# Retention layer followed by stick-breaking attention, with Strassen-Winograd block products

A Trainium2 kernel in Tile, and a series of changes to it. Each change is traced through the code, then its result is given.

The kernel treats 1,024 tokens as two halves of 512 (`HT`) and forms its projections as block products in seven numbered units, each block multiplied by three float32r matmuls on high and low parts, as in `mm3`. `run` lists the matmul chunks of each unit, and `merge` places side steps (statistics, transposes, attention heads) after chunks of the main list. Every operation is first recorded; `Plan` then orders the records with a cost model and `rec.emit(order)` issues them on the engines. SBUF tiles share slot groups such as "b" with 28 slots and "f" with 25, and the PSUM tags "ma", "mb", "z" and "o" have 2 banks each. A read depends on the writes recorded before it, so the recorded order of steps decides what a read may see.

## The inputs

The reference program's inputs, by name, type and shape:

~~~text
x: float32 [1, 1024, 1024]
ret_norm_pre: float32 [1, 1024]
ret_w_in: float32 [1, 1024, 6144]
ret_w_out: float32 [1, 2048, 1024]
ret_norm_post: float32 [1, 1024]
kv_norm: float32 [1024]
w_kv: float32 [1024, 3072]
sb_norm_pre: float32 [1, 1024]
sb_w_in: float32 [1, 1024, 3072]
sb_w_out: float32 [1, 2048, 1024]
sb_norm_post: float32 [1, 1024]
~~~

## The kernel

This version passes the check below. Parts that the changes do not touch are left out, as marked.

~~~python
import math
from contextlib import ExitStack
import numpy as np
import concourse.bass as bass
import concourse.tile as tile
from concourse import mybir
from concourse._compat import with_exitstack
F32 = mybir.dt.float32
F32R = mybir.dt.float32r
AF = mybir.ActivationFunctionType
ALU = mybir.AluOpType
D = 1024
SEQ = 1024
HT = 512
NH = 4
QK = 256
VD = 512
NPAIR = 4
EPS = 1e-6
GAMMA = [math.exp(math.log1p(-(2.0 ** (-5.0 - h)))) for h in range(NH)]
SKEW = 2
LEAD = 2
QSCALE = 1.0 / math.sqrt(128.0)
G_PRE, G_POST, G_KV, G_SB, G_SBPOST = range(5)
PEE, ACTE, DVEE, POOLE, SPE = range(5)
ENGINES = ("tensor", "scalar", "vector", "gpsimd", "sync")
LAG = {(PEE, ACTE): 37, (PEE, DVEE): 38, (PEE, SPE): 31, (PEE, POOLE): 60,
# ... lines 28 to 31 left out
OVERLAP = (0, 100, 80, 45, 0)
DMA_SPARE = 300.0
DMA_QUEUE = 2000.0
DMA_TIME = 4000.0
PE_AHEAD = 100
class Tile:
# ... lines 38 to 45 left out
    def ap(self):
        if self.real is None:
            kw = dict(tag=self.tag, bufs=self.bufs) if self.bufs else {}
            self.real = self.pool.tile(self.shape, self.dt, name=self.name, **kw)
        return self.real
class View:
# ... lines 52 to 60 left out
    def unsqueeze(self, n):
        return self._to(("unsqueeze", (n,), {}), np.expand_dims(self.cells, n))
    def broadcast_to(self, shape):
        return self._to(("broadcast_to", (shape,), {}), self.cells)
    def rearrange(self, how, **kw):
# ... lines 66 to 79 left out
    def mask(self):
# ... lines 81 to 86 left out
        return m
    def size(self):
        return self.cells.size
    def ap(self):
# ... lines 91 to 107 left out
def _real(x):
    return x.ap() if isinstance(x, View) else x
class Op:
    pass
class Recorder:
# ... lines 113 to 146 left out
    def cost(self, o, out, ins):
# ... lines 148 to 156 left out
        if e == PEE:
            fp = ins[0].tile.dt == F32 and m == "transpose"
            w = (id(ins[0].tile), ins[0].chain) if m == "matmul" else (id(ins[0].tile), 0)
            key = (ins[0].tile.name, int(ins[0].cells.flat[0]))
            new, self.last_weights = key != self.last_weights, key
            if m == "transpose":
                pace = 109 if fp else 62
            elif ins[0].tile.dt == F32:
                pace = 224 if n == 1 else 1.6 * n
            else:
                pace = n * 0.4434 if n >= 256 else max(n * 0.4434, 112 if new else 57)
            o.step, o.took = pace, pace + 162
            return
        if e == ACTE:
            base = 171 + 0.833 * n if psum else 212 + 0.805 * n
            o.took = base + (80 if small == 1 else 180 if small else 0)
        elif e == DVEE:
            if m == "tensor_tensor_scan":
                o.took, o.port = 225 + 2.0 * n, True
            elif m in ("tensor_tensor", "scalar_tensor_tensor"):
                two = sum(1 for x in ins if x.size() > 4) > 1
                o.port = two and not psum
                o.took = (208 if m[0] == "s" and not psum else 147) + 1.046 * n
            elif m == "bn_stats":
                o.took = 692
            else:
                o.took = 140 + 1.05 * n
        else:
            o.port = True
            if m == "affine_select":
                o.took = 180 + 0.89 * n
            elif kw.get("op") == ALU.pow or ALU.pow in o.args:
                o.took = 390 + 160 * n
            else:
                o.took = 186 + 2.16 * n
        o.step = o.took - OVERLAP[e]
    def emit(self, order):
        for o in order:
# ... lines 195 to 237 left out
class Plan:
# ... lines 239 to 262 left out
    def limits(self, when, end):
# ... lines 264 to 272 left out
        return late
    def run(self, late, look=True):
        ops = self.ops
        n = len(ops)
# ... lines 277 to 308 left out
        def best(e):
            if e == PEE:
                c = None
                for i in pe[:PE_AHEAD]:
                    if need[i]:
                        continue
                    r = possible(i)
                    if r is None:
                        continue
                    r = max(r, free[e])
                    if c is None or r < c[0] - 30:
                        c = (r, i)
                    if r < free[e] + 30:
                        break
                return c
            c = []
            begin = max(free[e], server - DMA_QUEUE) if e == SPE else free[e]
            for i in waiting[e]:
                r = possible(i)
                if r is not None:
                    c.append((max(r, begin), late[i], i))
            if not c:
                return None
            t0 = min(c)[0]
            t, l, i = min((x for x in c if x[0] <= t0 + 30), key=lambda x: (x[1], x[2]))
            if look:
                step = 385 if e == SPE else ops[i].step
                for x in c:
                    if t < x[0] < t + step and x[1] < l and x[1] < t + step:
                        if l > x[0] + (385 if e == SPE else ops[x[2]].step):
                            t, l, i = x
                            step = 385 if e == SPE else ops[i].step
            return t, i
# ... lines 342 to 387 left out
    def best(self, rounds=3):
        ops = self.ops
        when, t = [0.0] * len(ops), 6000.0
        for o in ops:
            if o.engine == PEE:
                when[o.i] = t
                t += o.step
        found = None
        for _ in range(rounds):
            late = self.limits(when, t + 9000.0)
            order, start, end = self.run(late)
            if found is None or max(end) < found[0]:
                found = (max(end), [ops[i] for i in order], start)
            for o in ops:
                if o.engine == PEE:
                    when[o.i] = start[o.i]
                    t = start[o.i]
        return found
@with_exitstack
def trunk(ctx, tc, xT, wts, gains, trig, ident_in, cols, grow_in, out):
    nc = rec = Recorder(tc.nc)
    sb = ctx.enter_context(tc.tile_pool(name="sb", bufs=1))
    ps = ctx.enter_context(tc.tile_pool(name="ps", bufs=1, space=bass.MemoryType.PSUM))
    dr = ctx.enter_context(tc.tile_pool(name="dr", bufs=1, space=bass.MemoryType.DRAM))
    BUFS = dict(b=28, f=25, w=7, small=24, col=8, ma=2, mb=2, z=2, o=2)
    GROUP = dict(xh="b", v="b", A="b", AT="b", S="b", ko="b", sgn="b", sc0="b", sc1="b", sc2="f", sc3="f", raw="b", wraw="f", f2="f",
                 sg="f", vo="f", tab="f", acc="f", qk="w", oT="w", whl="w", op="w", on="w")
    cnt = [0]
    def S(tag, shape, dt=F32):
        cnt[0] += 1
        group = GROUP.get(tag, tag)
        return rec.tile(sb, [128] + list(shape), dt, f"{tag}{cnt[0]}", tag=group, bufs=BUFS[group])
    def PS(tag):
        cnt[0] += 1
        return rec.tile(ps, [128, 512], F32, f"p{tag}{cnt[0]}", tag=tag, bufs=BUFS[tag], psum=True)
    def DRAM(name, dt):
        return rec.tile(dr, [128, 1024], dt, name, dram=True)
    def hl(tag):
        return S(tag, [2, 512], F32R)
    def f32(ap):
        return ap.bitcast(F32)
    def dma(dst, src, eng=nc.sync):
        eng.dma_start(dst.bitcast(F32), src.bitcast(F32))
    V, A_, G, MM = nc.vector, nc.scalar, nc.gpsimd, nc.tensor.matmul
    gn = rec.tile(sb, [128, 48], F32, "gn")
    dma(gn[:, 0:40], gains)
    cc = rec.tile(sb, [128, 32], F32, "cc")
    ncc = rec.tile(sb, [128, 16], F32, "ncc")
    mhalf = rec.tile(sb, [128, 8], F32, "mhalf")
    V.memset(mhalf[:], -0.5)
    warm = rec.tile(sb, [128, 8], F32, "warm")
    A_.activation(warm[:], mhalf[:], AF.Sigmoid)
    ident = rec.tile(sb, [128, 128], F32, "ident")
    identr = rec.tile(sb, [128, 128], F32R, "identr")
    onesr = rec.tile(sb, [128, 128], F32R, "onesr")
    ones = rec.tile(sb, [128, 128], F32, "ones")
# ... lines 444 to 454 left out
    def gcol(which, c):
        return gn[:, which * 8 + c:which * 8 + c + 1]
    def mm3(p, lh, ll, rh, rl, start, stop, goes_on=False):
        kw = dict(skip_group_check=True) if goes_on else {}
        MM(p, lh, rh, start=start, stop=False, **kw)
        MM(p, lh, rl, start=False, stop=False, **kw)
        MM(p, ll, rh, start=False, stop=stop, **kw)
    class Chunks(list):
        def __init__(self, chunks, pre=None):
            super().__init__(chunks)
            self.pre = pre
# ... lines 466 to 474 left out
    def ahead(n, make):
        box = {}
        def get(u):
            if u < n and u not in box:
                box[u] = make(u)
            return box.get(u)
        return get
    def merge(main, *sides, nxt=None):
        done = [0] * len(sides)
        for i, m in enumerate(main):
            if nxt and nxt.pre and i == len(main) - 2:
                nxt.pre()
            m()
            for k, (steps, lead, tail) in enumerate(sides):
                n = len(main) - lead - tail
                upto = min(len(steps), len(steps) * max(0, i + 1 - lead) // n)
                while done[k] < upto:
                    steps[done[k]]()
                    done[k] += 1
    def sumsq(acc, src, c, eng):
        if not acc:
            acc.append(S("acc", [512]))
            A_.activation(acc[0][:], src, AF.Square)
        else:
            t = S("f2", [512])
            A_.activation(t[:], src, AF.Square)
            eng.tensor_tensor(acc[0][:], acc[0][:], t[:], ALU.add)
    def rstd_col(acc):
        p = PS("z")
        for b in range(4):
            MM(p[:, b:b + 1], acc[:, 128 * b:128 * b + 128], ones[:, 0:1], start=True, stop=True)
        ms = S("small", [4])
        V.tensor_scalar(ms[:], p[:, 0:4], 1.0 / D, EPS, ALU.mult, ALU.add)
        col = S("col", [4])
        G.tensor_tensor(col[:], ms[:], mhalf[:, 0:4], ALU.pow)
        return col
    def diag(col):
        d = hl("sgn")
        for b in range(4):
            n = slice(128 * b, 128 * b + 128)
            V.tensor_scalar(d[:, 0, n], ident[:], col[:, b:b + 1], None, ALU.mult)
            V.scalar_tensor_tensor(d[:, 1, n], ident[:], col[:, b:b + 1], f32(d[:, 0, n]), ALU.mult, ALU.subtract)
        return d
    def short_row(col):
        d = S("sgn", [512])
        for b in range(4):
            n = slice(128 * b, 128 * b + 128)
            if b % 2:
                A_.activation(d[:, n], ident[:], AF.Copy, scale=col[:, b:b + 1])
            else:
                V.tensor_scalar(d[:, n], ident[:], col[:, b:b + 1], None, ALU.mult)
        return d
    def psum_row(d):
        p = PS("z")
        MM(p[:], ones[:], d[:], start=True, stop=True)
        return p
    def keep_row(d):
        p = PS("z")
        for l in range(2):
            MM(p[:], onesr[:], d[:, l, :], start=l == 0, stop=l == 1)
        row = S("acc", [512])
        A_.activation(row[:], p[:], AF.Copy)
        return row
    def split(dst, src, scale=None):
        if scale is None:
            A_.activation(dst[0], src, AF.Copy)
            V.tensor_tensor(dst[1], src, f32(dst[0]), ALU.subtract)
        else:
            A_.activation(dst[0], src, AF.Copy, scale=scale)
            V.scalar_tensor_tensor(dst[1], src, scale, f32(dst[0]), ALU.mult, ALU.subtract)
    def flat(x):
        return x[:, :, :].rearrange("p a b -> p (a b)")
# ... lines 547 to 549 left out
    av_d = [[[rec.tile(dr, [128, 512], F32, f"av{t}{h}{b}", dram=True) for b in range(4)] for h in range(NH)] for t in range(2)]
    aqk_d = [[[rec.tile(dr, [128, 512], F32, f"aqk{t}{h}{n}", dram=True) for n in range(4)] for h in range(NH)] for t in range(2)]
    ag_d = [[[rec.tile(dr, [128, 512], F32, f"ag{t}{h}{b}", dram=True) for b in range(4)] for h in range(NH)] for t in range(2)]
# ... lines 553 to 555 left out
    g_d = [[[rec.tile(dr, [128, 512], F32, f"g{t}{p}{f}", dram=True) for f in range(4)] for p in range(NPAIR)] for t in range(2)]
    class Ctx:
        pass
    def a_prep():
        X = Ctx()
        X.op = {n: [None] * 4 for n in range(1, 8)}
        X.u = {7: [None] * 4, 2: [None] * 4}
        X.raw = [[None] * 4, [None] * 4]
        X.acc, X.col, X.d, X.row = [None, None], [None, None], [None, None], [None, None]
        X.cos, X.sin, X.big = [None, None], [None, None], {}
        def tables():
            for t in range(2):
                X.cos[t], X.sin[t] = S("tab", [512]), S("tab", [512])
                dma(X.cos[t][:], trig[0, :, HT * t:HT * t + HT])
                dma(X.sin[t][:], trig[1, :, HT * t:HT * t + HT])
        def hi_lo(x, src, scale=None):
            split((x[:, 0, :], x[:, 1, :]), src, scale)
        def big(n, i, tag):
            if i % 2 == 0:
                X.big[n] = S(tag, [2, 2, 512], F32R)
            return X.big[n][:, i % 2]
        def load(t, i, parts=(1, 0)):
            if X.raw[t][i] is None:
                X.raw[t][i] = S("S", [2, 512])
            raw = X.raw[t][i]
            for c in parts:
                k = 128 * (i + 4 * c)
                for o, w in ((0, 128), (128, 384)) if t and i == 0 and c else ((0, 512),):
                    dma(raw[:, c, o:o + w], xT[k:k + 128, HT * t + o:HT * t + o + w])
        def unnormed(t, i):
            raw, g0, g1 = X.raw[t][i], gcol(G_PRE, i), gcol(G_PRE, 4 + i)
            if t:
# ... lines 588 to 590 left out
                else:
                    for n in (slice(0, 128), slice(128, 512)):
                        split((x[:, 0, n], x[:, 1, n]), raw[:, 1, n], g1)
            else:
                x = X.u[7][i] = big(7, i, "qk")
                f = S("f2", [512])
                A_.activation(f[:], raw[:, 0], AF.Copy, scale=g0)
                V.scalar_tensor_tensor(f[:], raw[:, 1], g1, f[:], ALU.mult, ALU.subtract)
                hi_lo(x, f[:])
        def squares(t, i):
            raw = X.raw[t][i]
            if i == 0:
                X.acc[t] = S("acc", [512])
            for c in range(2):
                if i == 0 and c == 0:
                    A_.activation(X.acc[t][:], raw[:, c], AF.Square)
                else:
                    f = S("f2", [512])
                    A_.activation(f[:], raw[:, c], AF.Square)
                    V.tensor_tensor(X.acc[t][:], X.acc[t][:], f[:], ALU.add)
        def col(t):
            X.col[t] = rstd_col(X.acc[t])
        def dia(t):
            X.d[t] = diag(X.col[t])
        def row(t):
            X.row[t] = keep_row(X.d[t])
        def normed(t, i):
            raw = X.raw[t][i]
            for c in range(2):
                V.scalar_tensor_tensor(raw[:, c], raw[:, c], gcol(G_PRE, i + 4 * c), X.row[t][:], ALU.mult, ALU.mult)
        def op1(i):
            normed(1, i)
            x = X.op[1][i] = hl("xh")
            hi_lo(x, X.raw[1][i][:, 0])
        def op56(i):
# ... lines 626 to 628 left out
            t6 = S("f2", [512])
            V.tensor_tensor(t5[:], b[:, 0], a[:, 0], ALU.subtract)
            V.scalar_tensor_tensor(t6[:], t5[:], -1.0, a[:, 1], ALU.mult, ALU.subtract)
            V.scalar_tensor_tensor(b[:, 0], t6[:], -1.0, b[:, 1], ALU.mult, ALU.subtract)
            x = X.op[6][i] = hl("xh")
            hi_lo(x, t6[:])
            x = X.op[5][i] = big(5, i, "qk")
            hi_lo(x, t5[:])
        def op34(i):
            a, b = X.raw[0][i], X.raw[1][i]
            x = X.op[3][i] = hl("xh")
            hi_lo(x, a[:, 1])
            x = X.op[4][i] = hl("xh")
            hi_lo(x, b[:, 0])
        def op27(i):
            a, b = X.raw[0][i], X.raw[1][i]
            V.tensor_tensor(a[:, 0], a[:, 1], a[:, 0], ALU.subtract)
            x = X.op[7][i] = hl("xh")
            hi_lo(x, a[:, 0])
            x = X.op[2][i] = big(2, i, "oT")
            hi_lo(x, b[:, 1])
        X.load, X.unnormed, X.squares, X.tables = load, unnormed, squares, tables
        X.stat = [[lambda f=f, t=t: f(t) for f in (col, dia, row)] for t in range(2)]
        X.late = [lambda f=f, i=i: f(i) for f in (op56, op34, op27) for i in range(4)]
        X.op1 = [lambda i=i: op1(i) for i in range(4)]
        return X
    def rope(x1, x2, cos, sin):
        t1, t2, t3, t4 = [S("f2", [512]) for _ in range(4)]
        V.tensor_tensor(t1[:], x1[:], cos[:], ALU.mult)
        V.tensor_tensor(t3[:], x1[:], sin[:], ALU.mult)
        V.tensor_tensor(t2[:], x2[:], sin[:], ALU.mult)
        V.tensor_tensor(t4[:], x2[:], cos[:], ALU.mult)
        G.tensor_tensor(t1[:], t1[:], t2[:], ALU.subtract)
        G.tensor_tensor(t3[:], t3[:], t4[:], ALU.add)
        return t1, t3
    class AHead:
        def __init__(self, t, h):
            self.t, self.h = t, h
        def fetch(self):
            x, h = [], self.h
            for n in range(4):
                raw = S("f2", [512])
                dma(raw[:], aqk_d[self.t][h][n][:])
                x.append(hl("ko"))
                split((x[n][:, 0, :], x[n][:, 1, :]), raw[:], None if h < 2 else -1.0)
            self.q, self.k = x[:2], x[2:]
# ... lines 675 to 684 left out
        def scores(self):
            self.fetch()
            q, k = self.q, self.k
            self.sc, self.kn = [], []
            def kt(tb):
                p = PS("z")
                for l in range(2):
# ... lines 692 to 711 left out
        def mix(self):
# ... lines 713 to 765 left out
            def normed():
# ... lines 767 to 771 left out
                self.on.append(on)
            def first():
                self.fetch_values()
                o(0)
# ... lines 776 to 798 left out
    class Out:
        def __init__(self, base, o_d, turned, y, put):
            self.base, self.o_d, self.turned, self.y, self.put = base, o_d, turned, y, put
            self.units = [(n, i) for n in (1, 5, 3, 6, 7, 4, 2) for i in range(4)]
            self.get = ahead(28, lambda at: (self.weights(*self.units[at]), self.operand(*self.units[at])))
            self.banks, self.kept, self.s, self.x = {}, {}, {}, {}
        def pieces(self, x):
            return x[:, 0, :], x[:, 1, :]
        def weights(self, n, i):
            def load(j, half):
                raw = S("raw", [1024])
                dma(raw[:], wts[self.base + 8 * j + 4 * half + i])
                return raw
# ... lines 812 to 815 left out
            if n in (1, 2, 4):
                a = load(*{1: (0, 0), 2: (0, 1), 4: (1, 1)}[n])
            elif n == 7:
                a = plus(load(1, 0), load(0, 0))
            elif n == 6:
                a = self.s[i]
            elif n == 5:
                a = self.s[i] = plus(load(1, 0), load(1, 1))
            else:
                a = plus(self.s[i], load(0, 0))
                a = plus(load(0, 1), a)
            split(self.pieces(w), a[:])
            return w
        def operand(self, n, i):
            def load(t, half):
                raw = S("raw", [1024])
                dma(raw[:], self.o_d[t][2 * half + i // 2][i % 2][:])
                return raw
            if n in (1, 2, 3):
                a = load(*{1: (1, 0), 2: (1, 1), 3: (0, 1)}[n])
            elif n in (5, 7):
                a, b = (load(1, 0), load(0, 0)) if n == 5 else (load(0, 1), load(0, 0))
                V.tensor_tensor(a[:], a[:], b[:], ALU.subtract)
                if n == 5:
                    self.x[i] = a
            else:
                a, b = self.x[i], load(0, 1) if n == 6 else load(1, 1)
                V.scalar_tensor_tensor(a[:], a[:], -1.0, b[:], ALU.mult, ALU.subtract)
            if n == 2 and self.turned:
                x = [hl("AT") for _ in range(2)]
                for kk in range(2):
                    split((x[kk][:, 0], x[kk][:, 1]), a[:, 512 * kk:512 * kk + 512])
                return x
            x = S("op", [2, 1024], F32R)
            split(self.pieces(x), a[:])
            return [x[:, :, 512 * kk:512 * kk + 512] for kk in range(2)]
        def done(self, n, b, p):
            k = self.kept
            if n in (1, 5, 3):
                k[n, b] = S("f2", [512])
                A_.activation(k[n, b][:], p[:], AF.Copy)
            elif n == 6:
                u, y = S("f2", [512]), self.y(0, 0, b)
                V.tensor_tensor(u[:], p[:], k[1, b][:], ALU.add)
                V.tensor_tensor(y, u[:], k[3, b][:], ALU.add)
                k[6, b] = u
                self.put(0, 0, b, y)
            elif n == 7:
                u, y = k[6, b], self.y(0, 1, b)
                V.tensor_tensor(u[:], p[:], u[:], ALU.add)
                V.scalar_tensor_tensor(y, u[:], -1.0, k[5, b][:], ALU.mult, ALU.subtract)
                self.put(0, 1, b, y)
            elif n == 4:
                y = self.y(1, 1, b)
                V.scalar_tensor_tensor(y, p[:], -1.0, k[6, b][:], ALU.mult, ALU.subtract)
                self.put(1, 1, b, y)
            else:
                y = self.y(1, 0, b)
                V.tensor_tensor(y, p[:], k[1, b][:], ALU.add)
                self.put(1, 0, b, y)
        def multiply(self, n, i, kk, b, bank):
            w, x = self.get(self.units.index((n, i)))
            w, x = w[:, :, 512 * kk:512 * kk + 512], x[kk]
            l, r = (x, w) if self.turned else (w, x)
            cl = slice(128 * b, 128 * b + 128)
            mm3(bank[:], l[:, 0, cl], l[:, 1, cl], r[:, 0, :], r[:, 1, :], n != 3 and i + kk == 0, i == 3 and kk == 1, goes_on=n == 3)
            if i == 3 and kk == 1:
                self.done(n, b, bank)
        def chunk(self, n, i, kk):
            at = self.units.index((n, i))
            if kk == 0:
                self.get(at)
                self.get(at + 1)
                if i == 0 and n != 3:
                    self.banks[n] = [PS(tag) for tag in banks4]
            for b in range(4):
                self.multiply(n, i, kk, b, self.banks[5 if n == 3 else n][b])
        def chunks(self, *which):
            first = self.units.index((which[0], 0))
            return Chunks([lambda n=n, i=i, kk=kk: self.chunk(n, i, kk) for n in which for i in range(4) for kk in range(2)],
                          lambda: self.get(first))
        def last(self):
            first = self.units.index((2, 0))
            def chunk(b, i):
                if b == 0:
                    self.get(first + i)
                    self.get(first + i + 1)
                if i == 0:
                    self.banks[b] = PS(banks4[b])
                for kk in range(2):
                    self.multiply(2, i, kk, b, self.banks[b])
            return Chunks([lambda b=b, i=i: chunk(b, i) for b in range(4) for i in range(4)], lambda: self.get(first))
    def a_post(t, acc, hold):
        box = {}
        def stat1():
            box["col"] = rstd_col(acc[0])
        def stat2():
            box["d"] = short_row(box["col"]) if t else diag(box["col"])
        def row():
            box["rows"] = psum_row(box["d"]) if t else keep_row(box["d"])
            box["acc"] = S("acc", [512])
        def load(k):
            y, raw = box[k] = hold[k % 4][:, k // 4], S("tab", [512])
            dma(raw[:], xT[128 * k:128 * k + 128, HT * t:HT * t + HT])
        def add(k):
            c2, c = divmod(k, 2)
            y, raw = box[k]
            V.scalar_tensor_tensor(y[:], y[:], gcol(G_POST, k), box["rows"][:], ALU.mult, ALU.mult)
            V.tensor_tensor(y[:], y[:], raw[:], ALU.add)
            dma(h_d[t][c2][:, 512 * c:512 * c + 512], y[:])
        def square(k):
            y, raw = box[k]
            if k == 0:
                A_.activation(box["acc"][:], y[:], AF.Square)
            else:
                A_.activation(raw[:], y[:], AF.Square)
                V.tensor_tensor(box["acc"][:], box["acc"][:], raw[:], ALU.add)
        def stat3():
            colh[t] = rstd_col(box["acc"])
        return [stat1, stat2, row] + in_turn(8, 3, load, add, square) + [stat3]
    def in_turn(n, lead, load, add, square=None):
        def step(k):
            if k == 0:
                for i in range(lead):
                    load(i)
            if k + lead < n:
                load(k + lead)
            add(k)
            if square and k:
                square(k - 1)
            if square and k == n - 1:
                square(k)
        return [lambda k=k: step(k) for k in range(n)]
    def pair(k):
        if k % 3 == 2:
            return S("tab", [512]), S("tab", [512])
        x = S("S", [2, 512])
        return x[:, 0], x[:, 1]
    def c_stats(t):
        box = {}
        def dia():
            box["d"] = short_row(colh[t]) if t else diag(colh[t])
        def row():
            rowh[t] = psum_row(box["d"]) if t else keep_row(box["d"])
        return [dia, row]
    def h_rows(t, i, hold):
        raw = hold[t][i]
        V.tensor_tensor(raw[:], raw[:], rowh[t][:].unsqueeze(1).broadcast_to([128, 2, 512]), ALU.mult)
        return raw
    def c_prep(hold):
        X = Ctx()
# ... lines 967 to 969 left out
        def hi_lo(n, i, src, tag="xh"):
# ... lines 971 to 974 left out
            else:
                x = hl("xh")
            X.op[n][i] = x
            split((x[:, 0, :], x[:, 1, :]), src)
        def early(i, c):
            if c:
                X.raw[i] = h_rows(0, i, hold)
            hi_lo(1 + c, i, X.raw[i][:, c])
        def rows(i):
            a, b = X.raw[i], h_rows(1, i, hold)
            t6 = S("f2", [512])
# ... lines 986 to 1002 left out
    class Group:
        def __init__(self, base, kind, gain, X, banks, order, early=(), keep=True, alone=False):
            self.base, self.kind, self.gain, self.X = base, kind, gain, X
            self.raw = kind[0] in "vg"
# ... lines 1007 to 1026 left out
            def load(j, half, kt):
                raw = S("wraw", [512])
                dma(raw[:], wts[self.base + 4 * j + 2 * half + kt // 2, :, 512 * (kt % 2):512 * (kt % 2) + 512])
                return raw[:]
# ... lines 1031 to 1103 left out
        def chunks(self, *which):
# ... lines 1105 to 1125 left out
            def done(n, b, p):
                k = lambda m: kept.get((m, b))
                if n in early:
                    c = copy(p)
                    if self.store is None:
                        kept[n, b] = c
                    else:
                        d = self.store[n, b] = rec.tile(dr, [128, 512], F32, f"s{self.base}{n}{b}", dram=True)
                        dma(d[:], c[:])
                    return
                if n == 6 or n in (1, 2) and not k(3 - n) or n == (7 if self.alone else 5) and 7 not in early:
                    kept[n, b] = copy(p)
                if n == 1 and 2 in early:
                    self.put(1, 0, b, scaled(2, b, p), 1)
                elif n in (1, 2) and k(3 - n):
                    self.put(1, 0, b, plus(k(3 - n), p), 1)
                elif n == 6 and 7 in early:
                    if 3 in early:
                        V.tensor_tensor(k(3)[:], k(3)[:], k(6)[:], ALU.add)
                        V.tensor_tensor(k(6)[:], k(6)[:], k(7)[:], ALU.add)
                        kept[67, b] = k(6)
                    else:
                        c = kept[67, b] = S("f2", [512])
                        scaled(7, b, k(6), c)
                elif n == 5 and 7 in early:
                    if 3 in early:
                        self.put(0, 0, b, plus(k(3), p), 1)
                    self.put(0, 1, b, plus(k(67), p), -1)
                elif n == 3:
                    self.put(0, 0, b, plus(k(6), p), 1)
                elif n == (5 if self.alone else 7):
                    self.put(0, 1, b, plus(k(12 - n), p), -1)
                elif n == 4:
                    self.put(1, 1, b, scaled(7, b, p) if 7 in early else p[:], -1)
            def chunk(n, i, kk):
                at = self.units.index((n, i))
                if kk == 0:
                    self.get(at)
                    if at < last:
                        self.get(at + 1)
                    if i == 0 and self.store is not None and n not in early:
                        for m in {1: (2,), 6: (7,)}.get(n, ()):
                            if m in early:
                                fetch(m)
                    if i == 0 and n in self.starts:
                        self.banks[n] = [PS(tag) for tag in self.starts[n]]
                w, kt = self.get(at), 2 * i + kk
                banks = self.banks[self.onto.get(n, n)]
                fresh = n in self.starts
                x = (self.X.u if self.raw and n in early else self.X.op)[n][kt]
                if self.base == 0 and n == 2 and kt < 2:
                    cl = slice(512 * kk, 512 * kk + 512)
                    for l, r in ((0, 0), (0, 1), (1, 0)):
                        for b in range(4):
                            MM(banks[b][:], x[:, l, 128 * b:128 * b + 128], w[:, r, cl], start=kt + l + r == 0, stop=False)
                    return
                for b in range(4):
                    p = banks[b]
                    if self.kind[0] in "Vvg":
                        bl, cl = slice(128 * b, 128 * b + 128), slice(512 * kk, 512 * kk + 512)
                        mm3(p[:], x[:, 0, bl], x[:, 1, bl], w[:, 0, cl], w[:, 1, cl], fresh and kt == 0, kt == 3, goes_on=not fresh)
                    else:
                        cl = slice(512 * kk + 128 * b, 512 * kk + 128 * b + 128)
                        mm3(p[:], w[:, 0, cl], w[:, 1, cl], x[:, 0, :], x[:, 1, :], fresh and kt == 0, kt == 3, goes_on=not fresh)
                if kt == 3:
                    for b in range(4):
                        done(n, b, banks[b])
# ... lines 1193 to 1195 left out
    class CPair:
# ... lines 1197 to 1200 left out
        def load(self, hh):
            for n in (hh, 2 + hh):
                x = self.kq[n] = hl("ko")
                dma(flat(x), kq_d[self.t][self.pr][n][:])
            if self.t:
                self.ko = hl("ko")
                dma(flat(self.ko), kq_d[0][self.pr][hh][:])
            if hh == 0:
                self.v = []
                for b in range(4):
                    x = S("v", [2, 2, 256], F32R)
                    dma(x[:].rearrange("p h l e -> p (h l e)"), v_d[self.t][self.pr][b][:])
                    self.v.append(x)
        def rows(self, hh):
            box = {}
            def row(tb, part):
                if tb == 0 and part == 0:
                    self.load(hh)
                    box["k"] = self.ko if self.t else None
                K, Q, off = self.kq[hh], self.kq[2 + hh], self.off
                w = 128 * tb + 128
                W = off + w
                if part == 0:
                    box["a"] = S("A", [1024]) if self.t else S("f2", [512])
                    box["n"] = S("sgn", [1024]) if self.t else S("f2", [512])
                a, n = box["a"], box["n"]
                ql = slice(128 * tb, 128 * tb + 128)
                o, KK, ww = (0, box["k"], 512) if self.t and part == 0 else (off, K, w)
                p = PS("z")
                mm3(p[:, :ww], Q[:, 0, ql], Q[:, 1, ql], KK[:, 0, :ww], KK[:, 1, :ww], True, True)
                A_.activation(n[:, o:o + ww], p[:, :ww], AF.Sigmoid, scale=-1.0)
                A_.activation(a[:, o:o + ww], p[:, :ww], AF.Sigmoid)
                if part == self.t:
                    dg = slice(W - 128, W)
                    G.affine_select(n[:, dg], n[:, dg], [[-1, 128]], ALU.is_gt, 1.0, base=0, channel_multiplier=1)
                    G.affine_select(a[:, dg], a[:, dg], [[-1, 128]], ALU.is_gt, 0.0, base=0, channel_multiplier=1)
                    V.tensor_tensor_scan(n[:, :W][:, ::-1], n[:, :W][:, ::-1], n[:, :W][:, ::-1], 1.0, ALU.mult, ALU.bypass)
                    V.tensor_tensor(a[:, :W - 1], a[:, :W - 1], n[:, 1:W], ALU.mult)
                    self.A[hh].append(a)
# ... lines 1240 to 1286 left out
    def finish(t):
        ht, box, parts = [], {}, [None] * 4
        def fetch():
            for _ in range(4):
                ht.append(S("A", [1024]))
        def turn(nh, tb):
            if tb == 0:
                box["h"] = []
# ... lines 1295 to 1299 left out
            for k in range(4):
                o = 512 * (k % 2) + 128 * tb
                nc.tensor.transpose(p[:, 128 * k:128 * k + 128], box["h"][k // 2][:, o:o + 128], ident[:])
            A_.activation(ht[tb][:, 512 * nh:512 * nh + 512], p[:], AF.Copy)
        def done(nh, tb, y):
            if not gain:
                gain.append(S("A", [1024]))
                dma(gain[0][:], grow_in)
            ms, q, cl = S("small", [1]), S("f2", [512]), slice(512 * nh, 512 * nh + 512)
            A_.activation(q[:], y, AF.Square, scale=1.0 / math.sqrt(D), accum_out=ms[:])
            if parts[tb] is None:
                if tb == 0:
                    A_.activation(warm[:, 0:1], ms[:], AF.Sqrt)
                V.tensor_scalar(ms[:], ms[:], EPS, None, ALU.add)
                z = S("A", [1024])
                V.tensor_tensor(z[:, cl], y, gain[0][:, cl], ALU.mult)
                parts[tb] = ms, z
                return
            m0, z = parts[tb]
            r = S("col", [4])
            A_.activation(ms[:], ms[:], AF.Sqrt, bias=m0[:])
            V.reciprocal(r[:, 0:1], ms[:])
            if t + tb == 0:
                seen = S("small", [1])
                V.tensor_scalar(seen[:], ident[:, 0:1], -1.0, 1.0, ALU.mult, ALU.add)
                V.tensor_tensor(r[:, 0:1], r[:, 0:1], seen[:], ALU.mult)
            V.tensor_tensor(z[:, cl], y, gain[0][:, cl], ALU.mult)
            rows = out[HT * t + 128 * tb:HT * t + 128 * tb + 128, :]
            for c in (1 - nh, nh) if t and tb >= 2 else (None,):
                n = slice(512 * c, 512 * c + 512) if c is not None else slice(0, 1024)
                V.scalar_tensor_tensor(z[:, n], z[:, n], r[:, 0:1], ht[tb][:, n], ALU.mult, ALU.add)
                dma(rows[:, n], z[:, n])
        return [fetch] + [lambda nh=nh, tb=tb: turn(nh, tb) for nh in range(2) for tb in range(4)], done
    gain = []
    colh, rowh = [None, None], [None, None]
    def run():
        pend = []
        def go(main, sides=None):
            if pend:
                m, s = pend.pop()
                merge(m, *(s() if s else []), nxt=main)
            if main is not None:
                pend.append((main, sides))
        sets = (banks4, ("z", "z", "o", "o"))
        def make_groups(base, kinds, X, early, keep, alone):
            order = [tuple(n for n in ((1, 2, 6, 7, 4, 5, 3) if at in alone else (1, 2, 6, 5, 7, 3, 4)) if n not in early[at]) for at in range(6)]
            return order, [Group(base + 8 * at, kind, gain, X, sets[::-1] if at % 2 and at not in alone else sets, order[at], early[at], keep[at], at in alone)
                           for at, (kind, gain) in enumerate(kinds)]
        X = a_prep()
# ... lines 1349 to 1352 left out
        U = [AHead(t, h) for t, h in ((0, 0), (1, 0), (0, 1), (1, 1), (0, 2), (0, 3), (1, 2), (1, 3))]
# ... lines 1354 to 1378 left out
        for at, group in enumerate(groups):
            if at == 0:
                go(group.chunks(*order[0]), lambda: [(X.late[4:], 0, 4)])
            elif at == 5:
                go(group.chunks(1, 2))
                go(group.chunks(6), lambda: [(U[0].scores(), 0, 0)])
                for k, n in enumerate((7, 4, 5, 3)):
                    go(group.chunks(n), unit(k))
            else:
                if at == 2:
                    X.tables()
                go(group.chunks(*order[at]))
        hold, acc = [[None] * 4 for _ in range(2)], [[], []]
        def held(t, j, b):
            if hold[t][b] is None:
                hold[t][b] = S("S", [2, 512])
            return hold[t][b][:, j]
        Y = Out(48, o_d, False, held, lambda t, j, b, y: sumsq(acc[t], y, 4 * j + b, V))
        for k, n in enumerate((1, 5, 3, 6)):
            go(Y.chunks(n), unit(4 + k))
        go(Y.chunks(7))
        X, load, plain, late = c_prep(hold)
        post0, post1 = a_post(0, acc[0], hold[0]), []
        go(Y.chunks(4), lambda: [(post0[:9], 0, 0)])
        go(Y.chunks(2), lambda: [(post0[9:] + c_stats(0) + load, 0, 0)])
        kinds = (("K", G_KV), ("Q", G_SB), ("V0", G_KV), ("G0", G_SB), ("V1", G_KV), ("G1", G_SB))
        early = ((2,), (2,), (2,), (2,), (2,), (2,))
        order, groups = make_groups(64, kinds, X, early, (False,) * 6, (4, 5))
        post = a_post(1, acc[1], hold[1])
        steps = [[(post[:3], 2, 0)], [(plain + post[3:6], 0, 0)], [(post[6:9], 0, 0)], [(post[9:], 0, 0)], [(c_stats(1), 0, 0)], [(late[:2], 0, 0)]]
        for at in range(6):
            go(groups[at].chunks(2), lambda at=at: steps[at])
        heads = [(0, 0), (0, 1), (1, 0), (1, 1), (0, 2), (0, 3), (1, 2), (1, 3)]
        P = {h: CPair(*h) for h in heads}
        seq = [(h, hh) for h in heads for hh in range(2)]
        def head(k):
            h, hh = seq[k]
            x = [(P[h].mix(hh), 0, 0)]
            if k + 1 < len(seq):
                h, hh = seq[k + 1]
                x.append((P[h].rows(hh), 0, 0))
            return x
        for at, group in enumerate(groups[:4]):
            go(group.chunks(*order[at]), (lambda: [(late[2:], 0, 16)]) if at == 0 else None)
        for at, first in ((4, 0), (5, 4)):
            n = order[at]
            go(groups[at].chunks(n[0]), None if first else lambda: [(P[seq[0][0]].rows(0), 0, 0)])
            for k in range(4):
                go(groups[at].chunks(n[k + 1]), lambda k=k: head(first + k))
            go(groups[at].chunks(n[5]))
        turns, done = zip(*[finish(t) for t in range(2)])
        Y = Out(112, oc_d, True, lambda t, j, b: S("f2", [512])[:], lambda t, j, b, y: done[t](j, b, y))
        for k, n in enumerate((1, 5, 3, 6)):
            for half in range(2):
                go(Y.chunks(n)[4 * half:4 * half + 4], lambda k=k, half=half: head(8 + 2 * k + half))
        go(Y.chunks(7), lambda: [(turns[0], 0, 1)])
        go(Y.chunks(4), lambda: [(turns[1], 0, 0)])
        go(Y.last())
        go(None)
    run()
    end, order, start = Plan(in_turn_of_buffers(rec.ops)).best()
    with tc.manual_schedule():
        rec.emit(order)
def _shape_constants():
# ... lines 1443 to 1448 left out
    for h in range(NH):
        for b in range(4):
            lg = math.log1p(-(2.0 ** (-5.0 - h)))
            t = 128 * b + p
            cols[:, 4 * h + b] = np.exp(-lg * t)
            cols[:, 16 + 4 * h + b] = EPS * 256.0 * np.exp(-2.0 * lg * t)
    return trig, np.eye(128, dtype=np.float32), cols.astype(np.float32)
def _in_units(w):
    return w.reshape(4, 2, 128, 512).transpose(0, 2, 1, 3).reshape(4, 128, 1024)
def kernel(x, ret_norm_pre, ret_w_in, ret_w_out, ret_norm_post, kv_norm, w_kv,
# ... lines 1459 to 1486 left out
    for name, a in ins.items():
        arrays[f"in_{name}_dram"] = a
        args.append(nc.dram_tensor(f"in_{name}_dram", a.shape, mybir.dt.from_np(a.dtype), kind="ExternalInput").ap())
    args.append(nc.dram_tensor("out_0_dram", (SEQ, D), F32, kind="ExternalOutput").ap())
# ... lines 1491 to 1495 left out
~~~

## The check

Each version is built for the chip and then run in the instruction-level simulator with its race detector on. The run must end, and the outputs must be finite and agree with the reference within bounds. A version can fail by a data race (a PSUM bank conflict among them), a semaphore race, a deadlock, NaN or inf, wrong values, a read of memory that it has not written, or a refusal by the build. The simulator fills memory that was never written with NaN and refuses most reads of bytes that still belong to an earlier tile. Tile gives a tile its slot at its first write; tiles of one tag take their slots in the order in which the code first writes them, while other ready work may be reordered; a deadlock over slots is found when the kernel is built.

## Change 1, to the kernel above

~~~diff
--- before.py
+++ after.py
@@ -1399,13 +1399,13 @@
         go(Y.chunks(7))
         X, load, plain, late = c_prep(hold)
         post0, post1 = a_post(0, acc[0], hold[0]), []
-        go(Y.chunks(4), lambda: [(post0[:9], 0, 0)])
-        go(Y.chunks(2), lambda: [(post0[9:] + c_stats(0) + load, 0, 0)])
+        go(Y.chunks(4), lambda: [(post0[:8], 0, 0)])
+        go(Y.chunks(2), lambda: [(post0[8:] + c_stats(0) + load, 0, 0)])
         kinds = (("K", G_KV), ("Q", G_SB), ("V0", G_KV), ("G0", G_SB), ("V1", G_KV), ("G1", G_SB))
         early = ((2,), (2,), (2,), (2,), (2,), (2,))
         order, groups = make_groups(64, kinds, X, early, (False,) * 6, (4, 5))
         post = a_post(1, acc[1], hold[1])
-        steps = [[(post[:3], 2, 0)], [(plain + post[3:6], 0, 0)], [(post[6:9], 0, 0)], [(post[9:], 0, 0)], [(c_stats(1), 0, 0)], [(late[:2], 0, 0)]]
+        steps = [[(post[:2], 2, 0)], [(plain + post[2:5], 0, 0)], [(post[5:8], 0, 0)], [(post[8:], 0, 0)], [(c_stats(1), 0, 0)], [(late[:2], 0, 0)]]
         for at in range(6):
             go(groups[at].chunks(2), lambda at=at: steps[at])
         heads = [(0, 0), (0, 1), (1, 0), (1, 1), (0, 2), (0, 3), (1, 2), (1, 3)]
~~~

The change moves each cut in the step lists `post0` and `post` one step earlier, so the step at each cut runs beside a later group of matmuls. Two things are to be checked: whether every step of both lists still runs once and before whatever reads its result, and whether the "z" bank held by `box["rows"]` of `a_post(1, ...)` still fits the order in which "z" tiles are first written.

`a_post` returns `[stat1, stat2, row]`, the eight steps of `in_turn(8, 3, load, add, square)` and `[stat3]`: entries 0 to 11. `post0[:8]` and `post0[8:]` cover them once, and so do `post[:2]`, `post[2:5]`, `post[5:8]` and `post[8:]`. At the last chunk of a group `upto` equals `len(steps)`, and `go` takes groups in code order, so list order is kept. `box["d"]` is written by entry 1 beside the first group and read by entry 2, after `plain`, beside the second. Meanwhile it holds a group "b" slot; its one reader, the matmul in `psum_row`, needs `ones` and a "z" bank but no operand from `plain`, so that slot is given back. `stat3` precedes `c_stats(0)` in one list and `c_stats(1)` by a group.

Tag "z" has 2 banks. `row`, entry 2, takes one, and its last reader is `add(7)` in entry 10. Entries 3 to 10 write no "z" tile; the list's next is in `stat3`, entry 11. A later tile that needs this bank waits for eight `scalar_tensor_tensor` reads of `hold[1]`, `gn` and the bank, all written earlier. No such read needs a later "z" tile, so every wait ends.

Verdict: it passes the check.

Result: the version passed the check.

## Change 2, to the kernel above

~~~diff
--- before.py
+++ after.py
@@ -831,6 +831,7 @@
                 raw = S("raw", [1024])
                 dma(raw[:], self.o_d[t][2 * half + i // 2][i % 2][:])
                 return raw
+            x = S("op", [2, 1024], F32R)
             if n in (1, 2, 3):
                 a = load(*{1: (1, 0), 2: (1, 1), 3: (0, 1)}[n])
             elif n in (5, 7):
@@ -841,14 +842,8 @@
             else:
                 a, b = self.x[i], load(0, 1) if n == 6 else load(1, 1)
                 V.scalar_tensor_tensor(a[:], a[:], -1.0, b[:], ALU.mult, ALU.subtract)
-            if n == 2 and self.turned:
-                x = [hl("AT") for _ in range(2)]
-                for kk in range(2):
-                    split((x[kk][:, 0], x[kk][:, 1]), a[:, 512 * kk:512 * kk + 512])
-                return x
-            x = S("op", [2, 1024], F32R)
             split(self.pieces(x), a[:])
-            return [x[:, :, 512 * kk:512 * kk + 512] for kk in range(2)]
+            return x
         def done(self, n, b, p):
             k = self.kept
             if n in (1, 5, 3):
@@ -873,14 +868,6 @@
                 y = self.y(1, 0, b)
                 V.tensor_tensor(y, p[:], k[1, b][:], ALU.add)
                 self.put(1, 0, b, y)
-        def multiply(self, n, i, kk, b, bank):
-            w, x = self.get(self.units.index((n, i)))
-            w, x = w[:, :, 512 * kk:512 * kk + 512], x[kk]
-            l, r = (x, w) if self.turned else (w, x)
-            cl = slice(128 * b, 128 * b + 128)
-            mm3(bank[:], l[:, 0, cl], l[:, 1, cl], r[:, 0, :], r[:, 1, :], n != 3 and i + kk == 0, i == 3 and kk == 1, goes_on=n == 3)
-            if i == 3 and kk == 1:
-                self.done(n, b, bank)
         def chunk(self, n, i, kk):
             at = self.units.index((n, i))
             if kk == 0:
@@ -888,23 +875,20 @@
                 self.get(at + 1)
                 if i == 0 and n != 3:
                     self.banks[n] = [PS(tag) for tag in banks4]
+            w, x = self.get(at)
+            banks = self.banks[5 if n == 3 else n]
+            sl = slice(512 * kk, 512 * kk + 512)
             for b in range(4):
-                self.multiply(n, i, kk, b, self.banks[5 if n == 3 else n][b])
+                cl = slice(512 * kk + 128 * b, 512 * kk + 128 * b + 128)
+                l, r = (x, w) if self.turned else (w, x)
+                mm3(banks[b][:], l[:, 0, cl], l[:, 1, cl], r[:, 0, sl], r[:, 1, sl], n != 3 and i + kk == 0, i == 3 and kk == 1, goes_on=n == 3)
+            if i == 3 and kk == 1:
+                for b in range(4):
+                    self.done(n, b, banks[b])
         def chunks(self, *which):
             first = self.units.index((which[0], 0))
             return Chunks([lambda n=n, i=i, kk=kk: self.chunk(n, i, kk) for n in which for i in range(4) for kk in range(2)],
                           lambda: self.get(first))
-        def last(self):
-            first = self.units.index((2, 0))
-            def chunk(b, i):
-                if b == 0:
-                    self.get(first + i)
-                    self.get(first + i + 1)
-                if i == 0:
-                    self.banks[b] = PS(banks4[b])
-                for kk in range(2):
-                    self.multiply(2, i, kk, b, self.banks[b])
-            return Chunks([lambda b=b, i=i: chunk(b, i) for b in range(4) for i in range(4)], lambda: self.get(first))
     def a_post(t, acc, hold):
         box = {}
         def stat1():
@@ -1319,10 +1303,6 @@
             r = S("col", [4])
             A_.activation(ms[:], ms[:], AF.Sqrt, bias=m0[:])
             V.reciprocal(r[:, 0:1], ms[:])
-            if t + tb == 0:
-                seen = S("small", [1])
-                V.tensor_scalar(seen[:], ident[:, 0:1], -1.0, 1.0, ALU.mult, ALU.add)
-                V.tensor_tensor(r[:, 0:1], r[:, 0:1], seen[:], ALU.mult)
             V.tensor_tensor(z[:, cl], y, gain[0][:, cl], ALU.mult)
             rows = out[HT * t + 128 * tb:HT * t + 128 * tb + 128, :]
             for c in (1 - nh, nh) if t and tb >= 2 else (None,):
@@ -1431,9 +1411,9 @@
         for k, n in enumerate((1, 5, 3, 6)):
             for half in range(2):
                 go(Y.chunks(n)[4 * half:4 * half + 4], lambda k=k, half=half: head(8 + 2 * k + half))
-        go(Y.chunks(7), lambda: [(turns[0], 0, 1)])
+        go(Y.chunks(7), lambda: [(turns[0], 0, 0)])
         go(Y.chunks(4), lambda: [(turns[1], 0, 0)])
-        go(Y.last())
+        go(Y.chunks(2))
         go(None)
     run()
     end, order, start = Plan(in_turn_of_buffers(rec.ops)).best()
~~~

The change drops `Y.last()`, `multiply`, the "AT" operands and the `seen` factor, and lets `turns[0]` spread to the end of `Y.chunks(7)`. Two things are to be checked: whether every half of `ht[tb]` is written before `done` reads it for the first 512 tokens, and whether the first row of `out` stays within bounds when `r` is not multiplied by `seen`.

`Y.chunks(7)` has 8 chunks, and `turns[0]` has 9 steps: `fetch`, four `turn(0, tb)`, four `turn(1, tb)`. `merge` calls `m()` and only then raises `upto`, here to 9 * (i + 1) // 8. After the seventh chunk that is 63 // 8 = 7, so `turn(1, 1)` is the last step recorded. The eighth chunk meets `if i == 3 and kk == 1:` and calls `self.done(n, b, banks[b])` for all four b. `self.put(0, 1, b, y)` leads to `done` in `finish(0)`, where unit 6 has already filled `parts[tb]`, so `ht[tb][:, n]` is read over `slice(0, 1024)`.

For tb = 2 only columns 0 to 511 are written; `turn(1, 2)` is recorded after the read. `ht[2]` took its slot of group "b" at `turn(0, 2)`, and "raw" tiles share that group, so its upper half still belongs to an earlier tile. A chip would add those stale numbers to `out`.

Without `seen`, `r` stays at or below 1/sqrt(`EPS`) = 1,000, but the refused read comes before `out` is compared.

Verdict: it reads memory that it has not written, or goes out of bounds.

Result: the version read memory that it had not written, or went out of bounds.

~~~text
RuntimeError: Attempt to read data for sbuf tensor A2773_15116 (id: 2242) accessed memory that's potentially conflicting with
  - raw2780_14913 (line 49, id: 2203)
~~~

## Change 3, to the kernel above

This one passes the check and is taken as given; later changes start from it.

~~~diff
--- before.py
+++ after.py
@@ -177,6 +177,8 @@
                 two = sum(1 for x in ins if x.size() > 4) > 1
                 o.port = two and not psum
                 o.took = (208 if m[0] == "s" and not psum else 147) + 1.046 * n
+            elif m == "tensor_reduce":
+                o.took = 140 + 1.05 * ins[0].size()
             elif m == "bn_stats":
                 o.took = 692
             else:
~~~

## Change 4, on top of change 3

~~~diff
--- before.py
+++ after.py
@@ -9,6 +9,7 @@
 F32R = mybir.dt.float32r
 AF = mybir.ActivationFunctionType
 ALU = mybir.AluOpType
+AX = mybir.AxisListType
 D = 1024
 SEQ = 1024
 HT = 512
@@ -504,36 +505,21 @@
     def rstd_col(acc):
         p = PS("z")
         for b in range(4):
-            MM(p[:, b:b + 1], acc[:, 128 * b:128 * b + 128], ones[:, 0:1], start=True, stop=True)
+            n = slice(128 * b, 128 * b + 128)
+            nc.tensor.transpose(p[:, n], acc[:, n], ident[:])
         ms = S("small", [4])
-        V.tensor_scalar(ms[:], p[:, 0:4], 1.0 / D, EPS, ALU.mult, ALU.add)
+        V.tensor_reduce(ms[:], p[:].rearrange("p (b n) -> p b n", b=4), AX.X, ALU.add)
+        V.tensor_scalar(ms[:], ms[:], 1.0 / D, EPS, ALU.mult, ALU.add)
         col = S("col", [4])
         G.tensor_tensor(col[:], ms[:], mhalf[:, 0:4], ALU.pow)
         return col
-    def diag(col):
-        d = hl("sgn")
+    def psum_row(col):
+        p = PS("z")
         for b in range(4):
-            n = slice(128 * b, 128 * b + 128)
-            V.tensor_scalar(d[:, 0, n], ident[:], col[:, b:b + 1], None, ALU.mult)
-            V.scalar_tensor_tensor(d[:, 1, n], ident[:], col[:, b:b + 1], f32(d[:, 0, n]), ALU.mult, ALU.subtract)
-        return d
-    def short_row(col):
-        d = S("sgn", [512])
-        for b in range(4):
-            n = slice(128 * b, 128 * b + 128)
-            if b % 2:
-                A_.activation(d[:, n], ident[:], AF.Copy, scale=col[:, b:b + 1])
-            else:
-                V.tensor_scalar(d[:, n], ident[:], col[:, b:b + 1], None, ALU.mult)
-        return d
-    def psum_row(d):
-        p = PS("z")
-        MM(p[:], ones[:], d[:], start=True, stop=True)
+            nc.tensor.transpose(p[:, 128 * b:128 * b + 128], col[:, b:b + 1].broadcast_to([128, 128]), ident[:])
         return p
-    def keep_row(d):
-        p = PS("z")
-        for l in range(2):
-            MM(p[:], onesr[:], d[:, l, :], start=l == 0, stop=l == 1)
+    def keep_row(col):
+        p = psum_row(col)
         row = S("acc", [512])
         A_.activation(row[:], p[:], AF.Copy)
         return row
@@ -563,7 +549,7 @@
         X.op = {n: [None] * 4 for n in range(1, 8)}
         X.u = {7: [None] * 4, 2: [None] * 4}
         X.raw = [[None] * 4, [None] * 4]
-        X.acc, X.col, X.d, X.row = [None, None], [None, None], [None, None], [None, None]
+        X.acc, X.col, X.row = [None, None], [None, None], [None, None]
         X.cos, X.sin, X.big = [None, None], [None, None], {}
         def tables():
             for t in range(2):
@@ -612,10 +598,8 @@
                     V.tensor_tensor(X.acc[t][:], X.acc[t][:], f[:], ALU.add)
         def col(t):
             X.col[t] = rstd_col(X.acc[t])
-        def dia(t):
-            X.d[t] = diag(X.col[t])
         def row(t):
-            X.row[t] = keep_row(X.d[t])
+            X.row[t] = keep_row(X.col[t])
         def normed(t, i):
             raw = X.raw[t][i]
             for c in range(2):
@@ -650,7 +634,7 @@
             x = X.op[2][i] = big(2, i, "oT")
             hi_lo(x, b[:, 1])
         X.load, X.unnormed, X.squares, X.tables = load, unnormed, squares, tables
-        X.stat = [[lambda f=f, t=t: f(t) for f in (col, dia, row)] for t in range(2)]
+        X.stat = [[lambda f=f, t=t: f(t) for f in (col, row)] for t in range(2)]
         X.late = [lambda f=f, i=i: f(i) for f in (op56, op34, op27) for i in range(4)]
         X.op1 = [lambda i=i: op1(i) for i in range(4)]
         return X
@@ -909,12 +893,10 @@
             return Chunks([lambda b=b, i=i: chunk(b, i) for b in range(4) for i in range(4)], lambda: self.get(first))
     def a_post(t, acc, hold):
         box = {}
-        def stat1():
+        def stat():
             box["col"] = rstd_col(acc[0])
-        def stat2():
-            box["d"] = short_row(box["col"]) if t else diag(box["col"])
         def row():
-            box["rows"] = psum_row(box["d"]) if t else keep_row(box["d"])
+            box["rows"] = psum_row(box["col"]) if t else keep_row(box["col"])
             box["acc"] = S("acc", [512])
         def load(k):
             y, raw = box[k] = hold[k % 4][:, k // 4], S("tab", [512])
@@ -934,7 +916,7 @@
                 V.tensor_tensor(box["acc"][:], box["acc"][:], raw[:], ALU.add)
         def stat3():
             colh[t] = rstd_col(box["acc"])
-        return [stat1, stat2, row] + in_turn(8, 3, load, add, square) + [stat3]
+        return [stat, row] + in_turn(8, 3, load, add, square) + [stat3]
     def in_turn(n, lead, load, add, square=None):
         def step(k):
             if k == 0:
@@ -954,12 +936,9 @@
         x = S("S", [2, 512])
         return x[:, 0], x[:, 1]
     def c_stats(t):
-        box = {}
-        def dia():
-            box["d"] = short_row(colh[t]) if t else diag(colh[t])
         def row():
-            rowh[t] = psum_row(box["d"]) if t else keep_row(box["d"])
-        return [dia, row]
+            rowh[t] = psum_row(colh[t]) if t else keep_row(colh[t])
+        return [row]
     def h_rows(t, i, hold):
         raw = hold[t][i]
         V.tensor_tensor(raw[:], raw[:], rowh[t][:].unsqueeze(1).broadcast_to([128, 2, 512]), ALU.mult)
@@ -1433,9 +1412,9 @@
         for k, n in enumerate((1, 5, 3, 6)):
             for half in range(2):
                 go(Y.chunks(n)[4 * half:4 * half + 4], lambda k=k, half=half: head(8 + 2 * k + half))
-        go(Y.chunks(7), lambda: [(turns[0], 0, 1)])
+        go(Y.chunks(7), lambda: [(turns[0], 0, 0)])
         go(Y.chunks(4), lambda: [(turns[1], 0, 0)])
-        go(Y.last())
+        go(Y.chunks(2))
         go(None)
     run()
     end, order, start = Plan(in_turn_of_buffers(rec.ops)).best()
~~~

The change computes row statistics with transposes and a `tensor_reduce`, builds rows by transposing a broadcast column, shortens the step lists, and replaces `Y.last()` by `Y.chunks(2)` with a new spread of `turns[0]`. Two things are to be checked: whether the uncut slices of `post0` and `post` still run every step in a valid order, and whether each half of `ht[tb]` is written before `done` reads it.

`a_post` now returns `[stat, row]`, eight `in_turn` steps and `[stat3]`: entries 0 to 10. `post0[:9]` and `post0[9:]` take 9 and 2 of them; `post[:3]`, `post[3:6]`, `post[6:9]` and `post[9:]` take 3, 3, 3 and 2. `row` reads `box["col"]` one entry after `stat` writes it, and `stat3` precedes the single step of `c_stats(t)` that reads `colh[t]`. The uncut slices hold.

`turns[0]` has 9 steps, `fetch`, `turn(0, 0)` to `turn(0, 3)` and `turn(1, 0)` to `turn(1, 3)`, beside the 8 chunks of `Y.chunks(7)`. With lead 0 and tail 0, 9 * 7 // 8 = 7 steps are recorded after the seventh chunk, ending with `turn(1, 1)`. The eighth chunk runs next: `multiply` reaches `self.done(n, b, bank)` for b = 0 to 3, and `put` calls `done` of `finish(0)`, which reads all 1,024 columns of `ht[tb]`.

For tb = 2 columns 512 to 1023 have no write yet. `ht[2]` got its group "b" slot at `turn(0, 2)`, a slot that "raw" tiles also use, so the read meets an earlier tile's bytes. A chip would put them into `out`.

Verdict: it reads memory that it has not written, or goes out of bounds.

Result: the version read memory that it had not written, or went out of bounds.

~~~text
RuntimeError: Attempt to read data for sbuf tensor A2767_15092 (id: 2237) accessed memory that's potentially conflicting with
  - raw2774_14889 (line 50, id: 2198)
~~~

## Change 5, on top of change 3

~~~diff
--- before.py
+++ after.py
@@ -9,6 +9,7 @@
 F32R = mybir.dt.float32r
 AF = mybir.ActivationFunctionType
 ALU = mybir.AluOpType
+AX = mybir.AxisListType
 D = 1024
 SEQ = 1024
 HT = 512
@@ -833,6 +834,7 @@
                 raw = S("raw", [1024])
                 dma(raw[:], self.o_d[t][2 * half + i // 2][i % 2][:])
                 return raw
+            x = S("op", [2, 1024], F32R)
             if n in (1, 2, 3):
                 a = load(*{1: (1, 0), 2: (1, 1), 3: (0, 1)}[n])
             elif n in (5, 7):
@@ -843,14 +845,8 @@
             else:
                 a, b = self.x[i], load(0, 1) if n == 6 else load(1, 1)
                 V.scalar_tensor_tensor(a[:], a[:], -1.0, b[:], ALU.mult, ALU.subtract)
-            if n == 2 and self.turned:
-                x = [hl("AT") for _ in range(2)]
-                for kk in range(2):
-                    split((x[kk][:, 0], x[kk][:, 1]), a[:, 512 * kk:512 * kk + 512])
-                return x
-            x = S("op", [2, 1024], F32R)
             split(self.pieces(x), a[:])
-            return [x[:, :, 512 * kk:512 * kk + 512] for kk in range(2)]
+            return x
         def done(self, n, b, p):
             k = self.kept
             if n in (1, 5, 3):
@@ -875,14 +871,6 @@
                 y = self.y(1, 0, b)
                 V.tensor_tensor(y, p[:], k[1, b][:], ALU.add)
                 self.put(1, 0, b, y)
-        def multiply(self, n, i, kk, b, bank):
-            w, x = self.get(self.units.index((n, i)))
-            w, x = w[:, :, 512 * kk:512 * kk + 512], x[kk]
-            l, r = (x, w) if self.turned else (w, x)
-            cl = slice(128 * b, 128 * b + 128)
-            mm3(bank[:], l[:, 0, cl], l[:, 1, cl], r[:, 0, :], r[:, 1, :], n != 3 and i + kk == 0, i == 3 and kk == 1, goes_on=n == 3)
-            if i == 3 and kk == 1:
-                self.done(n, b, bank)
         def chunk(self, n, i, kk):
             at = self.units.index((n, i))
             if kk == 0:
@@ -890,23 +878,20 @@
                 self.get(at + 1)
                 if i == 0 and n != 3:
                     self.banks[n] = [PS(tag) for tag in banks4]
+            w, x = self.get(at)
+            banks = self.banks[5 if n == 3 else n]
+            sl = slice(512 * kk, 512 * kk + 512)
             for b in range(4):
-                self.multiply(n, i, kk, b, self.banks[5 if n == 3 else n][b])
+                cl = slice(512 * kk + 128 * b, 512 * kk + 128 * b + 128)
+                l, r = (x, w) if self.turned else (w, x)
+                mm3(banks[b][:], l[:, 0, cl], l[:, 1, cl], r[:, 0, sl], r[:, 1, sl], n != 3 and i + kk == 0, i == 3 and kk == 1, goes_on=n == 3)
+            if i == 3 and kk == 1:
+                for b in range(4):
+                    self.done(n, b, banks[b])
         def chunks(self, *which):
             first = self.units.index((which[0], 0))
             return Chunks([lambda n=n, i=i, kk=kk: self.chunk(n, i, kk) for n in which for i in range(4) for kk in range(2)],
                           lambda: self.get(first))
-        def last(self):
-            first = self.units.index((2, 0))
-            def chunk(b, i):
-                if b == 0:
-                    self.get(first + i)
-                    self.get(first + i + 1)
-                if i == 0:
-                    self.banks[b] = PS(banks4[b])
-                for kk in range(2):
-                    self.multiply(2, i, kk, b, self.banks[b])
-            return Chunks([lambda b=b, i=i: chunk(b, i) for b in range(4) for i in range(4)], lambda: self.get(first))
     def a_post(t, acc, hold):
         box = {}
         def stat1():
@@ -1321,10 +1306,6 @@
             r = S("col", [4])
             A_.activation(ms[:], ms[:], AF.Sqrt, bias=m0[:])
             V.reciprocal(r[:, 0:1], ms[:])
-            if t + tb == 0:
-                seen = S("small", [1])
-                V.tensor_scalar(seen[:], ident[:, 0:1], -1.0, 1.0, ALU.mult, ALU.add)
-                V.tensor_tensor(r[:, 0:1], r[:, 0:1], seen[:], ALU.mult)
             V.tensor_tensor(z[:, cl], y, gain[0][:, cl], ALU.mult)
             rows = out[HT * t + 128 * tb:HT * t + 128 * tb + 128, :]
             for c in (1 - nh, nh) if t and tb >= 2 else (None,):
@@ -1433,9 +1414,9 @@
         for k, n in enumerate((1, 5, 3, 6)):
             for half in range(2):
                 go(Y.chunks(n)[4 * half:4 * half + 4], lambda k=k, half=half: head(8 + 2 * k + half))
-        go(Y.chunks(7), lambda: [(turns[0], 0, 1)])
+        go(Y.chunks(7), lambda: [(turns[0], 0, 0)])
         go(Y.chunks(4), lambda: [(turns[1], 0, 0)])
-        go(Y.last())
+        go(Y.chunks(2))
         go(None)
     run()
     end, order, start = Plan(in_turn_of_buffers(rec.ops)).best()
~~~

The change adds the name `AX`, makes `Out` use whole "op" tiles and `Y.chunks(2)` in place of `Y.last()`, removes `seen`, and changes the tail given to `turns[0]`. Two things are to be checked: whether token 0's row of `out` stays within bounds without the `seen` factor in `r`, and whether all of `turns[0]`'s writes to `ht` come before the reads in `done`.

For token 0 the strict `ALU.is_gt` mask with fill 0.0 leaves no column of `a`, so its exact `y` is zero and only rounding from the block sums and products of `Out` remains. The removed lines multiplied its `r` by 1 - 1 = 0. Now `r` is 1/sqrt of a sum that includes `EPS`, at most 1,000, and stays finite. Bounds on that row apply only to a run that ends.

`merge` runs each chunk of `Y.chunks(7)` before it advances `turns[0]`. With 9 steps over 8 chunks and tail 0, the counts after the chunks are 1, 2, 3, 4, 5, 6, 7 and 9. Before the eighth chunk, `fetch`, all four `turn(0, tb)`, `turn(1, 0)` and `turn(1, 1)` are recorded. That chunk calls `self.done(n, b, banks[b])` for four b, and through `put` the final `scalar_tensor_tensor` reads `ht[tb]` over columns 0 to 1023.

At tb = 2 the upper 512 columns are unwritten, since `turn(1, 2)` follows. The tile's slot came from group "b", shared with "raw", so those bytes belong to an earlier tile. A chip would add them to `out`.

Verdict: it reads memory that it has not written, or goes out of bounds.

Result: the version read memory that it had not written, or went out of bounds.

~~~text
RuntimeError: Attempt to read data for sbuf tensor A2773_15116 (id: 2242) accessed memory that's potentially conflicting with
  - raw2780_14913 (line 50, id: 2203)
~~~
